# A change to a kernel

A Trainium2 kernel in raw Bass. Each change is traced through the code before it is run; then its result is given, and at the end why.

## The inputs

From the reference program:

~~~python
D_MODEL = 1024
BATCH = 1
SEQ = 256
DEPTH = 2
GRID_W = 64
N_Q_HEADS = 8
N_KV_HEADS = 2
HEAD_DIM = 64
Q_BLOCK = 128
ROPE_THETA = 10000.0
ATTN_WIDTH = N_Q_HEADS * HEAD_DIM
KV_WIDTH = N_KV_HEADS * HEAD_DIM
SGU_GROUPS = 8
SGU_WIDTH = 512
SGU_GROUP_DIM = SGU_WIDTH // SGU_GROUPS
SGU_CHUNK = 128
Q_END = ATTN_WIDTH
K_END = Q_END + KV_WIDTH
V_END = K_END + KV_WIDTH
Z_END = V_END + 2 * SGU_WIDTH
GA_END = Z_END + D_MODEL
IN_COLS = GA_END + D_MODEL
N_EXPERTS = 64
TOP_K = 8
N_GROUPS = 8
TOPK_GROUPS = 4
EXPERT_FF = 256
SHARED_FF = 256
ROUTED_SCALE = 2.5
MOE_BLOCK = 128
ALPHA = (2 * DEPTH) ** 0.25
BETA = (8 * DEPTH) ** -0.25
CTX_LEN = 256
N_MIXERS = 2
N_ATT = (DEPTH + 1) // 2
N_RWKV = DEPTH // 2
ATT_Q_HEADS = D_MODEL // HEAD_DIM
ATT_KV_HEADS = ATT_Q_HEADS // 4
ATT_GROUP = ATT_Q_HEADS // ATT_KV_HEADS
WINDOW = 128
BLOCK = 128
ROPE_BASE = 10000.0
RWKV_HEADS = D_MODEL // HEAD_DIM
DECAY_LORA = 64
ICLR_LORA = 64
GATE_LORA = 128
D_FF = 4 * D_MODEL
def setup_inputs(seed=0):
    out = dict(first_inputs(seed))
    for name, value in second_inputs(seed + 1).items():
        if name != "x":
            out[name + "_2"] = value
    return out
def setup_inputs(seed=0):
    import zlib
    import numpy as np
    out = dict(_drawn_inputs(seed))
    spreads = {}
    factors = {'q_scale': 8.0,
     'k_scale': 8.0,
     'sgu_ln_g': 8.0,
     'sgu_ln_b': 8.0,
     'b_spatial': 8.0,
     'w_branch_a': 2.785,
     'att_q_gain_2': 8.0,
     'att_k_gain_2': 8.0,
     'att_sink_2': 8.0,
     'rwkv_w1_2': 5.009,
     'rwkv_w2_2': 4.826,
     'rwkv_gn_g_2': 2.769,
     'rwkv_gn_b_2': 28.036}
    for name, (base, spread) in spreads.items():
        noise = np.random.default_rng([zlib.crc32(name.encode()), seed]).standard_normal(out[name].shape)
        drawn = base * np.exp(spread * noise) if base else spread * noise
        out[name] = jnp.asarray(drawn.astype(out[name].dtype))
    for name, factor in factors.items():
        out[name] = (out[name] * factor).astype(out[name].dtype)
    return out
~~~

## The kernel

This version passes the check below. Parts that the changes do not touch are left out, as marked.

~~~python
import math
from itertools import chain, groupby
from contextlib import ExitStack
import numpy as np
import concourse.bass as bass
from concourse import mybir
from concourse.alu_op_type import AluOpType as ALU
ACT = mybir.ActivationFunctionType
F32 = mybir.dt.float32
F32R = mybir.dt.float32r
AX = mybir.AxisListType.X
ALPHA = 4.0 ** 0.25
NRING = 5
NEXTRA = 7
NAPART = 4
NROUND = 7680
NAHEAD = 3
FORMS = {1: (128,), 2: (64, 64), 3: (64, 32, 32)}
PLAN = (2, 2, 3, 3, 3, 1, 2, 2, 3, 1, 3, 3, 3, 3, 1, 3, 2, 3, 3, 3, 3, 1, 3, 3, 2, 3)
FIRST = (16, 17, 18, 19)
NR = len(PLAN)
NQ = NR // 2
# ... lines 23 to 34 left out
ARENA = 35144
EXPM05 = math.exp(-0.5)
class Values:
    def __init__(self):
        self.known, self.counting = {}, True
    def __getitem__(self, key):
        return self.known.get(key, (None, 1)) if self.counting else self.known[key]
    def last(self, *keys):
        return max((self[k] for k in keys), key=lambda x: x[1])
class Signal:
    def __init__(self, sem, at):
        self.sem, self.at, self.n = sem, at, 0
    def __call__(self, key=None, by=1):
# ... lines 48 to 55 left out
class Banks:
    def __init__(self, tiles):
        self.tiles, self.of = tiles, {}
        self.restart()
    def restart(self):
        self.freed, self.turn, self.among = [() for _ in self.tiles], 0, range(8)
    def take(self, key, *freed):
        i = self.among[self.turn % len(self.among)]
        self.turn += 1
        return self.hold(i, key, *freed)
    def hold(self, i, key, *freed):
        old, self.freed[i], self.of[key] = self.freed[i], freed, self.tiles[i]
        return self.tiles[i], old
class Slots:
    def __init__(self, tiles, places, landed):
        self.places, self.tiles, self.landed, self.of, self.at = places, tiles, landed, {}, {}
        self.restart()
    def restart(self):
        self.used, self.turn, self.size = [() for _ in self.tiles], 0, NRING
    def take(self, key, used):
        i = self.turn % self.size
        self.turn = i + 1
        old, self.used[i], self.of[key], self.at[key] = self.used[i], used, self.tiles[i], self.places[i]
        return i, self.tiles[i], old
# ... lines 80 to 88 left out
class ScalarSteps:
    def __init__(self, e, done):
        self.e, self.done = e, done
    def act(self, out, in_, func, key=None, bias=0.0, scale=1.0, accum=None):
        more = {} if accum is None else {"accum_out": accum}
        self.e.wait_ge(*self.done.now())
        self.e.activation(out, in_, func, bias=bias, scale=scale, **more).then_inc(*self.done(key))
    def cp(self, out, in_, key=None):
        self.act(out, in_, ACT.Copy, key)
    def fma(self, out, in_, scale, bias, key=None):
        self.act(out, in_, ACT.Identity, key, bias=bias, scale=scale)
class VectorSteps:
    def __init__(self, e, done):
        self.e, self.done = e, done
    def tt(self, out, a, b, op, key=None):
        self.e.wait_ge(*self.done.now())
        self.e.tensor_tensor(out, a, b, op).then_inc(*self.done(key))
    def stt(self, out, a, s, b, op0, op1, key=None):
        self.e.wait_ge(*self.done.now())
        self.e.scalar_tensor_tensor(out, a, s, b, op0, op1).then_inc(*self.done(key))
    def ts(self, out, a, s1, s2, op0, op1, key=None):
# ... lines 110 to 112 left out
    def fma(self, out, in_, scale, bias, key=None):
        self.ts(out, in_, scale, bias, ALU.mult, ALU.add, key)
    def red(self, out, a, op, key=None):
        self.e.wait_ge(*self.done.now())
        self.e.tensor_reduce(out, a, AX, op).then_inc(*self.done(key))
    def rcp(self, out, a, key=None):
        self.e.wait_ge(*self.done.now())
        self.e.reciprocal(out, a).then_inc(*self.done(key))
    def cp(self, out, a, key=None):
        self.e.wait_ge(*self.done.now())
        self.e.tensor_copy(out, a).then_inc(*self.done(key))
    def ms(self, out, value, key=None):
        self.e.wait_ge(*self.done.now())
        self.e.memset(out, value).then_inc(*self.done(key))
    def top8(self, out, a, key=None):
        self.e.wait_ge(*self.done.now())
        self.e.max(out, a).then_inc(*self.done(key))
    def drop8(self, out, vals, a, imm, key=None):
        self.e.wait_ge(*self.done.now())
        self.e.match_replace(out, vals, a, imm).then_inc(*self.done(key))
    def bns(self, out, a, key=None):
        self.e.wait_ge(*self.done.now())
        self.e.bn_stats(out, a).then_inc(*self.done(key))
    def bna(self, out, a, key=None):
        self.e.wait_ge(*self.done.now())
        self.e.bn_aggr(out, a).then_inc(*self.done(key))
    def scan(self, out, a, b, key=None):
# ... lines 140 to 148 left out
    ins = None
    for i, (a, b) in enumerate(pairs):
        ins = pe.matmul(out, a, b, start=start and i == 0, stop=stop and i == len(pairs) - 1)
    return ins
def program(nc, D, out):
    ctx = ExitStack()
    with ctx:
        def sb(name, n):
            return ctx.enter_context(nc.sbuf_tensor(name, [128, n], F32))
        at = Values()
        signals, reached = [], {}
        def signal(name):
            signals.append(Signal(ctx.enter_context(nc.semaphore(name)), at))
            return signals[-1]
        with nc.sbuf_tensor("rounded", [128, NROUND], F32R) as rounded:
            pass
        arena = sb("arena", ARENA + NRING * 2048)
        XS = sb("XS", 2048)
        ident = sb("ident", 128)
        ones = sb("ones", 128)
        eps5 = sb("eps5", 1)
        eps6 = sb("eps6", 1)
        epsg = sb("epsg", 1)
        cond = sb("cond", 8 * 4)
        condr = sb("condr", 8 * 32)
        mod1 = sb("mod1", 2 * 32)
        mod2 = sb("mod2", 2 * 96)
# ... lines 176 to 181 stand in the diff
        flags = ctx.enter_context(nc.sbuf_tensor("flags", [128, 320], mybir.dt.int32))
        psum = Banks([ctx.enter_context(nc.psum_tensor(f"ps{i}", [128, 512], F32)) for i in range(8)])
# ... lines 184 to 187 left out
        made = signal("pe_made")
        acted = signal("act_did")
        formed = signal("dve_did")
        filled = signal("pool_did")
# ... lines 192 to 196 left out
        tiles = [arena[:, o:o + 2048] for o in place]
        weights = Slots(tiles, place, [signal(f"landed{i}") for i in range(NRING + NEXTRA)])
        VO = D["voff"]
# ... lines 200 to 202 left out
        mv2 = mod2[:, :].rearrange("p (l v k s) -> p l v k s", l=2, v=6, k=8)
        XC = gates
        X = [XS[:, :].rearrange("p (k t) -> p k t", k=8), XC[:, :].rearrange("p (k t) -> p k t", k=8)]
# ... lines 206 to 209 left out
        def vec(name, n=8):
            o = VO[name]
            return vecs[:, o:o + n]
        def keep_warm(pe, b, n):
            for _ in range(n):
                pe.matmul(b[:, 0:256], ident[:, :], condr[:, 0:256], start=True, stop=True)
# ... lines 216 to 222 left out
        def load(sp, key, used, src, parts=None, also=()):
# ... lines 224 to 230 left out
            sp.dma_start(dst, src).then_inc(*weights.landed[i](key, 16))
        def freed(pe, old):
            for key in old:
                reach(pe, *at[key])
        def reach(pe, sem, n):
            if reached.get(sem, 0) < n:
                pe.wait_ge(sem, n)
                reached[sem] = n
# ... lines 239 to 251 left out
        def partial_dve(dve, do, n):
# ... lines 253 to 256 left out
            for k in (2 * q, 2 * q + 1):
                src = w[:, k % 2 * 1024:k % 2 * 1024 + 1024]
# ... lines 259 to 277 left out
        def mods_dve(dve, do, u):
            l, v = VECTORS[u]
            dve.wait_ge(*at["mod sums", u])
            if v in (2, 5):
                dve.wait_ge(*at["gate bias", l, v])
# ... lines 283 to 306 left out
        def later_dve(dve, do, i):
            for m in range(len(LATER_AT)):
                if LATER_AT[m] == i:
# ... lines 310 to 312 left out
                    if q == 0 and w > 1:
                        dve.wait_ge(*at["later rows", w - 2])
                    for k in (2 * q, 2 * q + 1):
                        src = piece[:, k % 2 * 1024:k % 2 * 1024 + 1024]
# ... lines 317 to 322 left out
        def later_mods_pe(pe, i):
            for w in range(len(LATER)):
                if ROWS_AT[w] == i:
# ... lines 326 to 333 left out
                    ins.then_inc(*made(("later rows", w)))
# ... lines 335 to 342 left out
        def later_mods_dve(dve, do, i):
            for w in range(len(LATER)):
                if ROWS_AT[w] == i:
                    dve.wait_ge(*at["later rows", w])
# ... lines 347 to 349 left out
                if TURNS_AT[w] == i:
                    l, v = LATER[w]
                    view = psum.of["later turned", w][:, 0:256].rearrange("p (c j s r) -> p j c s r", c=2, j=4, s=2)[:, :, :, :, 0]
                    bias = vecs[:, VO[f"b2_{l}"] + v * 8:VO[f"b2_{l}"] + v * 8 + 8].rearrange("p (j c) -> p j c", c=2)
# ... lines 354 to 357 left out
        class Pump:
            def __init__(self, opens, closes=None):
                self.opens, self.closes, self.open, self.next = opens, closes, None, 0
# ... lines 361 to 377 left out
        def pe_pump(pe):
            def opens(n, blk, l, v, q):
# ... lines 380 to 387 left out
                ins.then_inc(*made(("ada rows", n)))
# ... lines 389 to 398 left out
        def dve_pump(dve):
            do = VectorSteps(dve, formed)
            def opens(n, blk, l, v, q):
                if n > 1:
                    dve.wait_ge(*at["ada turned", n - 2])
                dve.wait_ge(*at["ada rows", n])
# ... lines 405 to 419 left out
        def turned_pe(pe, l, which, ready):
# ... lines 421 to 424 left out
            if l or which:
                keep_warm(pe, psum.of["turned", l, which, 0], 7 if which else 14)
                spare, old = psum.take(("turned warm", l, which))
# ... lines 428 to 452 left out
        LN = [small[:, 16:40].rearrange("p (t s c) -> p t s c", t=2, s=2), small[:, 48:52].rearrange("p (t c) -> p t c", t=2),
# ... lines 454 to 490 left out
            def __init__(self, name, spans, q, k, v, PP, PT, RR, out, mask=None, sinks=None):
                self.name, self.spans, self.q, self.k, self.v, self.out = name, spans, q, k, v, out
                self.mask, self.sinks, self.n = mask, sinks, len(spans) // 2
                w = 256 * max(spans)
                self.P = [PP[:, i * w:i * w + w] for i in range(8)]
                self.PT = [[[p[:, (g * 2 + x) * 512:(g * 2 + x) * 512 + 512] for x in range(2)] for g in range(max(spans))]
                           for p in PT]
                self.RR = [RR[:, i * 512:i * 512 + 512] for i in range(2)]
                self.top, self.low, self.sums, self.rest = (small[:, o:o + 64] for o in (200, 264, 328, 392))
# ... lines 500 to 640 left out
        def attend_act(act, H):
            do, name = ScalarSteps(act, acted), H.name
            for i in range(H.n + 2):
                for x in range(2):
                    h = 2 * i + x
                    for t in range(2):
                        if i < H.n:
# ... lines 648 to 652 left out
                            do.act(H.weights_of(h, t), H.scores_of(h, t), ACT.Exp, (name, "p", h, t), bias=H.low[:, n:n + 1],
                                   scale=0.125, accum=H.sums[:, n:n + 1])
# ... lines 655 to 672 left out
        def ended(eng, name, *others):
            for other in others:
                eng.wait_ge(*at["end", name, other])
# ... lines 676 to 678 left out
        class MixerMemory:
            def __init__(self):
                (self.hT, self.PQ, self.PQt, self.Z, self.GS, self.qT, self.kT, self.oaT, self.obT, self.yT,
                 self.PP, self.PT, self.gain, self.tabs, self.sg, self.sbv, self.lg, self.lb, self.ws, self.TM) = carve(
                    0, 2048, 1536, 1280, 2048, 4096, 1024, 512, 1024, 1024, 2048, 8 * 256, 2 * 512, 640, 256,
                    512, 512, 1024, 1024, 1024, 1536)
                self.hv = self.hT.rearrange("p (k t) -> p k t", k=8)
                self.PQv = self.PQ.rearrange("p (t n) -> p t n", t=2)
                self.Zv = self.Z.rearrange("p (t n) -> p t n", t=2)
                self.GSv = self.GS.rearrange("p (m t) -> p m t", m=16)
                self.q4 = self.PQv[:, :, 0:640].rearrange("p t (h d) -> p t h d", h=10)
                self.t4 = self.PQt.rearrange("p (t h d) -> p t h d", t=2, h=10)
                self.tb = self.tabs.rearrange("p (c t d) -> p c t d", c=2, t=2)
                self.g3 = self.gain.rearrange("p (h d) -> p h d", h=10)
                self.qv = self.qT.rearrange("p (a t) -> p a t", a=4)
                self.kv = self.kT.rearrange("p (a t) -> p a t", a=2)
                self.oav = self.oaT.rearrange("p (a t) -> p a t", a=4)
                self.obv = self.obT.rearrange("p (c t) -> p c t", c=4)
                self.yv = self.yT.rearrange("p (c t) -> p c t", c=8)
                self.wsv = self.ws.rearrange("p (g i) -> p g i", g=8)
        M = MixerMemory()
# ... lines 700 to 717 left out
        def gate_bias(pool, l, v):
            if l:
                ended(pool, ("mixer" if v == 2 else "moe", 0), "dve")
            pool.dma_start(gate[v // 3], D["b_gate"][l][(v // 3) * 1024:(v // 3) * 1024 + 1024].partition_broadcast(128)) \
                .then_inc(*tables[f"gate_bias_{v}"](("gate bias", l, v), 16))
# ... lines 723 to 743 left out
        def mixer_pe(pe, pump, l):
# ... lines 745 to 786 left out
            for a in range(3):
                b, old = psum.take(("qkT", l, a), ("qkT out", l, a))
                freed(pe, old)
                for s in range(2):
                    for t in range(2):
                        if a < 2:
                            src = M.q4[:, t, 4 * a + 2 * s:4 * a + 2 * s + 2, :].rearrange("p h d -> p (h d)")
                        else:
                            src = M.TM[:, t * 256 + s * 128:t * 256 + s * 128 + 128]
# ... lines 796 to 872 left out
        def mixer_dve(dve, pump, l):
# ... lines 874 to 912 left out
            dve.wait_ge(*at["sgu root", l])
# ... lines 914 to 956 left out
        class ExpertMemory:
            def __init__(self):
                (self.hT, self.lg, self.lb, xe0, xe1, self.HA, self.HX, sw0, sw1, self.Gt, self.GtR, self.sc, self.sl,
                 self.mk, self.gt, self.gm, self.gs, self.sid, self.order, self.scaled) = carve(
# ... lines 961 to 966 stand in the diff
                self.mkT, self.GtT = xe1[0:64, 0:256], xe1[0:64, 256:512]
                self.keys, self.moved, self.at = xe1[0:64, 512:576], xe1[0:64, 576:640], xe1[0:64, 640:642]
# ... lines 969 to 980 left out
        E = ExpertMemory()
        ACC = 4
        def over(eng, done, l, block):
# ... lines 984 to 990 left out
            with eng.Else():
                if n:
                    eng.wait_ge(done.sem, n)
                eng.sem_inc(done.sem, done.n - n)
# ... lines 995 to 1002 left out
        def rounds(l):
            for p in range(-1, NR):
                Q = (p + 3) // 2 if p % 2 else (p + 2) // 2
                ks = (range(4) if p % 2 else range(4, 8)) if Q < NQ else ()
                yield p, p + 1 if p < NR - 1 else None, Q, ks
        def moe_pool(pool, l):
            ended(pool, ("mixer", l), "pe", "act", "dve")
            pool.dma_start(E.order, D["order"]).then_inc(*tables["order"](("order", l), 16))
            pool.dma_start(E.lg, D["ln2_g"][l].partition_broadcast(128)).then_inc(*tables["moe"](None, 16))
            pool.dma_start(E.lb, D["ln2_b"][l].partition_broadcast(128)).then_inc(*tables["moe"](("moe", l), 16))
        def expert_rows(eng, name, l, e, first=FIRST):
# ... lines 1014 to 1037 left out
        def moe_pe(pe, l):
# ... lines 1039 to 1065 left out
            pe.matmul(b[:, n:2 * n], ones[:, :], E.mk[:, o:o + n], start=False, stop=True).then_inc(*made(("first places", l)))
# ... lines 1067 to 1112 left out
            def places():
# ... lines 1114 to 1120 left out
                pe.matmul(b[:, 128:192], ones[:, :], E.mk[:, 64:128], start=False, stop=True).then_inc(*made(("places", l)))
            for p, new, Q, ks in rounds(l):
# ... lines 1123 to 1228 left out
                def add(nh):
                    reach(pe, *at["yl", l, p, nh])
                    for t in range(2):
                        for y_ in (E.YH, E.YL):
                            ins = pe.matmul(psum.tiles[ACC + t * 2 + nh][:, :], E.ST[p % 2][:, t * 128:t * 128 + 128],
# ... lines 1234 to 1239 stand in the diff
                    if ks:
                        gather(Q, ks[2 * nh], 2 + nh)
# ... lines 1242 to 1246 left out
        def moe_act(act, l):
# ... lines 1248 to 1253 left out
            act.wait_ge(*at["ln", ("mixer", l), 1])
# ... lines 1255 to 1263 left out
            def gather(Q, k):
                act.wait_ge(*at["xe", l, Q, k - k % 2])
                do.fma(E.XE[Q % 2][:, k * 256:k * 256 + 256],
                       psum.of["xe", l, Q, k - k % 2][:, k % 2 * 256:k % 2 * 256 + 256],
                       mod1[:, o + 8 + k:o + 9 + k], mod1[:, o + k:o + k + 1], ("xe out", l, Q, k))
# ... lines 1269 to 1274 stand in the diff
                        y = slice(nh * 512, nh * 512 + 512)
                        do.cp(E.YH[:, y], E.YF[:, y], ("yh", l, p, nh))
                if new is not None:
# ... lines 1278 to 1290 left out
                if new == LATE:
                    act.wait_ge(*at["flags", l])
# ... lines 1293 to 1298 stand in the diff
            for r in (2 * Q, 2 * Q + 1):
                for w, same in groupby(zip(places_of(r), columns_of(r)), lambda c: c[1][1] - c[1][0]):
# ... lines 1301 to 1308 left out
        def moe_dve(dve, l):
# ... lines 1310 to 1401 left out
            for p, new, Q, ks in rounds(l):
# ... lines 1403 to 1410 left out
                if p >= 0:
                    for nh in range(2):
                        dve.wait_ge(*at["yd", l, p, nh])
                        if p:
# ... lines 1415 to 1420 stand in the diff
                        do.tt(E.YL[:, y], E.YF[:, y], f32(E.YH[:, y]), ALU.subtract, ("yl", l, p, nh))
                if new is not None:
# ... lines 1423 to 1449 left out
            dve.wait_ge(*at["moe", l])
            for nh in range(2):
                dve.wait_ge(*at["added", l, NR - 1, nh])
                for t in range(2):
                    do.bns(LN[0][:, t, nh, :], psum.tiles[ACC + t * 2 + nh][:, :])
                    if nh:
                        ln_stats(do, ("moe", l), t)
# ... lines 1457 to 1468 stand in the diff
            freed(pe, old)
            reach(pe, *at[key, "squared", s])
            group(pe, b[:, 0:256], [(ones[:, :], sq[:, k, :]) for k in range(8)]).then_inc(*made((key, "squares", s)))
        def norm_act(act, do, key, l, which, s, sq, R, AB, dst_of, *waits):
            x = X[s]
            for w in waits:
                act.wait_ge(*w)
            do.act(sq, x, ACT.Square, (key, "squared", s))
            norm_root(act, do, key, s, R)
            norm_scale(act, do, key, l, which, s, sq, AB, dst_of)
        def norm_root(act, do, key, s, R):
            act.wait_ge(*at[key, "squares", s])
            do.act(R, psum.of[key, "squares", s][:, 0:256], ACT.Sqrt, (key, "root", s), bias=eps6[:, 0:1],
                   scale=1.0 / 1024)
        def norm_scale(act, do, key, l, which, s, sq, AB, dst_of):
            ab = AB[:, s * 8:s * 8 + 8]
            act.wait_ge(*at[key, "scaled", s])
            for k in range(1, 8, 2):
                do.fma(dst_of(s, k), sq[:, k, :], ab[:, k:k + 1], mv2[:, l, 3 * which, k, s:s + 1], (key, "normed", s, k))
        def norm_dve(dve, do, key, l, which, s, sq, R, AB, dst_of):
            norm_factor(dve, do, key, l, which, s, R, AB)
            norm_rest(dve, do, key, l, which, s, sq, R, AB, dst_of)
        def norm_factor(dve, do, key, l, which, s, R, AB):
            ab = AB[:, s * 8:s * 8 + 8]
            do.stt(ab, mv2[:, l, 3 * which + 1, :, s], 1.0, vec(f"n{which + 1}g{l}"), ALU.add, ALU.mult)
            dve.wait_ge(*at[key, "root", s])
# ... lines 1495 to 1500 left out
        def eighths_act(act, do, key, l, which, streams, m, added):
# ... lines 1502 to 1509 left out
            for k in range(1, 8, 2):
                for s in streams:
                    act.wait_ge(*at[key, "scaled", s, k // 2])
                    do.fma(m.dst_of(s, k), m.sq[s][:, k, :], m.AB[:, s * 8 + k:s * 8 + k + 1],
                           mv2[:, l, 3 * which, k, s:s + 1], (key, "normed", s, k))
        def eighths_pe(pe, key, streams, m):
            banks = []
# ... lines 1517 to 1520 left out
            for k in range(8):
                for s, b in zip(streams, banks):
                    reach(pe, *at[key, "squared", s, k])
                    ins = pe.matmul(b[:, 0:256], ones[:, :], m.sq[s][:, k, :], start=k == 0, stop=k == 7)
                    if k == 7:
                        ins.then_inc(*made((key, "squares", s)))
        def eighths_dve(dve, do, key, l, which, streams, m):
            for s in streams:
                norm_factor(dve, do, key, l, which, s, m.Rs[s], m.AB)
            for q in range(4):
                f = slice(2 * q, 2 * q + 2)
                for s in streams:
                    do.tt(m.sq[s][:, f, :], X[s][:, f, :], bc(m.Rs[s], 1, 2), ALU.mult, (key, "scaled", s, q))
                for s in streams:
                    k = 2 * q
                    do.fma(m.dst_of(s, k), m.sq[s][:, k, :], m.AB[:, s * 8 + k:s * 8 + k + 1],
                           mv2[:, l, 3 * which, k, s:s + 1], (key, "normed", s, k))
        def normed(eng, key, s):
            eng.wait_ge(*at[key, "normed", s, 6])
            eng.wait_ge(*at[key, "normed", s, 7])
# ... lines 1541 to 1550 left out
        class MlpMemory:
            def __init__(self, nseg):
# ... lines 1553 to 1559 left out
                else:
                    tokens, sq, rs, ab, x, ring, left, temps, rows, spread, diag = (
# ... lines 1562 to 1580 left out
            def dst_of(self, s, k):
                j, e = k // 2, k % 2
                part = self.raw[j // self.per][:, e, :, j % self.per, :]
                return part[:, s, :] if self.n == 256 else part
# ... lines 1585 to 1668 left out
        def rows_pe(pe, n):
# ... lines 1670 to 1680 left out
            ins.then_inc(*made(("rows", n)))
# ... lines 1682 to 1712 left out
        def mlp_act(act, l, nseg, before):
# ... lines 1714 to 1716 left out
            def squares(i):
# ... lines 1718 to 1732 left out
            if l:
                for n in range(6):
                    act.wait_ge(*at["rows", n])
# ... lines 1736 to 1783 left out
        def left_dve(dve, do, l, q):
# ... lines 1785 to 1787 left out
            dve.wait_ge(*at["squared", l, j + 1])
# ... lines 1789 to 1794 left out
        def tokens_dve(dve, do, l, nseg):
            m = MLP[l]
            for s in range(nseg):
                dve.wait_ge(*at[("mlp", l), "normed", s, 7])
# ... lines 1799 to 1816 left out
        def mlp_dve(dve, pump, l, nseg, before):
# ... lines 1818 to 1860 left out
            else:
                for t, h, c in ((0, 1, c12), (1, 0, c21)):
                    dve.wait_ge(*at["rows out", 2 + 2 * t + h])
                    do.tt(c, c, m.spread[h], ALU.mult)
                    do.tt(m.rows[t][h], c, m.rows[t][h], ALU.add, ("row", t, h))
        def rows_pool(pool):
            do, m, (c11, _, _, c22) = VectorSteps(pool, filled), MLP[1], results(1)
            pool.wait_ge(*at["rows out", 5])
# ... lines 1869 to 1872 left out
        def rows_sp(sp):
            for t, h in ((0, 0), (1, 1), (0, 1), (1, 0)):
                sp.wait_ge(*at["row", t, h])
# ... lines 1876 to 1879 left out
        class AttentionMemory:
            def first(self, h):
                return 1 - h // 16
            def __init__(self):
                (self.hT, self.PQ, self.tm, self.qT, self.kT, self.PP, self.PT, self.gain, self.tabs, own, self.mask, self.sk,
                 self.R, self.AB, self.TM) = carve(
                    0, 4096, 6144, 5120, 4096, 2048, 4096, 1024, 128, 256, 512, 512, 16, 256, 16, 2048, end=ARENA - 4096)
# ... lines 1887 to 1893 stand in the diff
                self.t4 = self.tm.rearrange("p (t h d) -> p t h d", t=4, h=20)
                self.tb = self.tabs.rearrange("p (c t d) -> p c t d", c=2, t=2)
                self.own = own.rearrange("p (m c t d) -> p m c t d", m=2, c=2, t=2)
                self.qv = v8(self.qT)
                self.kv = self.kT.rearrange("p (a t) -> p a t", a=4)
                self.ov = v8(self.oT)
                self.mk = self.mask.rearrange("p (t n) -> p t n", t=2)
# ... lines 1901 to 1906 stand in the diff
                                           B.first(h) * 256 + t * 128:B.first(h) * 256 + t * 128 + 128],
                         lambda h: B.kv[64 * (h % 2):64 * (h % 2) + 64, h % 16 // 4, B.first(h) * 256:512],
                         lambda h, c: B.PQv[:, B.first(h) * 2 + c, 1280 + 64 * (h % 16 // 4):1344 + 64 * (h % 16 // 4)],
                         B.PP, (B.tm[:, 0:2048], B.tm[:, 2048:4096]), B.PT,
                         lambda j: B.ov[:, j % 4 * 2:j % 4 * 2 + 2, B.first(4 * j) * 256:B.first(4 * j) * 256 + 256], B.mk, B.sk)
        def attention_pool(pool):
            ended(pool, ("moe", 1), "pe")
            pool.dma_start(B.gain, D["gain2"].partition_broadcast(128)).then_inc(*tables["attention"](None, 16))
# ... lines 1915 to 1920 stand in the diff
            load(sp, "ctx", ("columns", 1, 3), D["ctx"].rearrange("(t p) n -> p t n", p=128), 2)
            for i in QKV:
                load(sp, ("wqkv", i), ("qkv", i, 1), D["wqkv"][i])
            weights.size = NRING
            for _ in range(32):
# ... lines 1926 to 1945 stand in the diff
                        ins = pe.transpose(b[:, kk * 256 + t * 128:kk * 256 + t * 128 + 128], sv[:, t, k * 128:k * 128 + 128],
                                           ident[:, :])
                ins.then_inc(*made(("columns", s, k2)))
# ... lines 1949 to 1967 stand in the diff
                b, old = psum.take(("qkv", i, t), ("qkv out", i, t))
                freed(pe, old)
# ... lines 1970 to 1973 left out
                ins.then_inc(*made(("qkv", i, t)))
            for a in TURNS:
# ... lines 1976 to 1978 left out
                for t in range(4):
                    if a < 8:
                        src = B.q4[:, t, 2 * a:2 * a + 2, :].rearrange("p h d -> p (h d)")
                    else:
                        src = B.TM[:, t * 512 + (a - 8) * 128:t * 512 + (a - 8) * 128 + 128]
# ... lines 1984 to 1990 left out
            def projected(mt, s, *done):
# ... lines 1992 to 1995 left out
                c = mt % 2 * 128
# ... lines 1997 to 2002 stand in the diff
                    projected(OUT_AT.index((i, x)), 1, "context")
# ... lines 2004 to 2009 left out
        def attention_act(act):
            do = ScalarSteps(act, acted)
            act.wait_ge(*at["yf", 1, NR - 1, 1])
# ... lines 2013 to 2029 stand in the diff
                           ("qkv squares", i, t))
                do.cp(B.PQv[:, t, i * 256:i * 256 + 256], psum.of["qkv", i, t][:, 0:256], ("qkv out", i, t))
# ... lines 2032 to 2035 left out
            for a in TURNS[1::2]:
                act.wait_ge(*at["qkT 2", a])
                do.cp(B.qv[:, a, :] if a < 8 else B.kv[:, a - 8, :], psum.of["qkT 2", a][:, :], ("qkT 2 out", a))
            attend_act(act, b_heads())
            end("attention", "act", acted)
        def attention_dve(dve, pump):
# ... lines 2042 to 2054 stand in the diff
                return (w_[:, :, :, 0, :], w_[:, :, :, 1, :]) if n == 2 else (w_[:, :, 0, :], w_[:, :, 1, :])
            dve.wait_ge(*at["attention"])
            do.ts(B.sk, B.sk, -1.0, None, ALU.mult, None)
            for m in range(2):
                g = B.gain[:, 64 * m:64 * m + 64]
                do.tt(B.own[:, m, 0], B.tb[:, 0], bc(g, 1, 2), ALU.mult)
                for n in range(2):
# ... lines 2062 to 2067 stand in the diff
                ss = sums_of(i, t)
                dve.wait_ge(*at["qkv squares", i, t])
                do.red(ss, y, ALU.add, ("head sums", i, t))
                dve.wait_ge(*at["qkv out", i, t])
# ... lines 2072 to 2078 left out
                dve.wait_ge(*at["head root", i, t])
                do.rcp(ss, ss)
                do.tt(x, x, bc(ss, 2, 64), ALU.mult, ("roped 2", i, t) if i < 4 else None)
                if i == 4:
                    do.cp(B.TM[:, t * 512:t * 512 + 512].rearrange("p (g r d) -> p g r d", g=4, r=2), bc(x, 2, 2),
                          ("roped 2", 4, t))
            for a in TURNS[0::2]:
# ... lines 2086 to 2091 stand in the diff
                    dve.wait_ge(*at["attended", mt, 1])
# ... lines 2093 to 2098 stand in the diff
            end("attention", "dve", formed)
        READS = (0, 0, 256), (1, 64, 256), (1, 0, 64)
        READ_AT = 3, 1, 0
        PARTS = slice(128, 256), slice(0, 128)
        class ScanMemory:
            def __init__(self):
# ... lines 2105 to 2132 left out
            def dst_of(self, s, k):
                return self.h[:, k, :]
# ... lines 2135 to 2141 left out
        R = ScanMemory()
        class ScanBuffers:
            def __init__(self, d):
                (AR, BK, C, Ep, pc, GB, GK, GL0, GL1, Xn, Xt, Y, BN, KN, VN) = carve(
                    R.base + d * 9240, 1024, 1024, 512, 520, 16, 1024, 1024, *[512] * 8)
                self.AR, self.BK, self.GB, self.GK = (
                    a.rearrange("p (a e t) -> p a e t", a=8, e=2) for a in (AR, BK, GB, GK))
                self.GL = [v8(GL0), v8(GL1)]
                self.Xn, self.Xt, self.Y, self.C = (v8(a) for a in (Xn, Xt, Y, C))
                self.BKN, self.VU = [v8(BN), v8(KN)], [v8(VN), self.C]
                self.T, self.U1 = self.GL[0], self.Xn
                self.Ep = v8(Ep)
                self.after, self.until = (self.Ep[:, :, d:d + 64], self.Ep[:, :, 1 - d:65 - d])
                self.pc = [pc[:, i * 8:i * 8 + 8] for i in range(2)]
                c0 = d * 512
                self.mG = R.cs[:, c0:c0 + 128].rearrange("p (e t) -> p e t", e=2)
                self.level = [R.cs[:, c0 + 128 + 64 * i:c0 + 192 + 64 * i] for i in range(6)]
                self.I = R.cs[:, 1024:1088]
# ... lines 2160 to 2212 left out
        def features_pe(pe, s):
            def lora(name, src, m, n, low, nd):
# ... lines 2215 to 2219 left out
                group(pe, b[0:n, 0:256], [(w[:, k, :], src[:, k, :]) for k in range(8)]).then_inc(*made(("low " + name, s)))
# ... lines 2221 to 2250 left out
            ins.then_inc(*made(("kk sums", s)))
# ... lines 2252 to 2277 left out
        def spread_pe(pe, key, rows, ready, warm=0):
# ... lines 2279 to 2289 left out
        def spread_dve(dve, do, key, dst, done=None):
# ... lines 2291 to 2303 left out
        def features_act(act, s, before):
# ... lines 2305 to 2324 left out
            act.wait_ge(*at["kk sums", s])
# ... lines 2326 to 2365 left out
        def mix(do, s, m, dst, ks=range(8)):
# ... lines 2367 to 2962 left out
        def root_act(act, do, r):
            act.wait_ge(*at["var sums", r])
            do.act(R.var[r], banked(r, psum.of["var sums", r], 1)[:, 0, :], ACT.Sqrt, ("var root", r), bias=epsg[:, 0:1],
                   scale=1.0 / 64)
# ... lines 2967 to 3100 left out
            def root_act(self, act, do, part):
                act.wait_ge(*at["half squares", part])
                do.act(self.m.Rs[0][:, PARTS[part]], psum.of["half squares", part][:, 0:128], ACT.Sqrt, ("half root", part),
                       bias=eps6[:, 0:1], scale=1.0 / 1024)
# ... lines 3105 to 3294 left out
        weights.fresh = None
        for engine in (sync, tensor, scalar, vector, pool):
            engine(rehearsal)
        at.counting = False
# ... lines 3299 to 3321 left out
    I = {k: np.asarray(v) for k, v in I.items()}
# ... lines 3323 to 3383 left out
    bias = 63.0 - np.arange(64)
    bias[list(FIRST)] = 2.0 ** 20 * (len(FIRST) - np.arange(len(FIRST)))
# ... lines 3386 to 3391 left out
    row, col = (t // 64 - 2).astype(np.float32), (t % 64 - 32).astype(np.float32)
# ... lines 3393 to 3465 left out
~~~

## The check

Each version is built for the chip and then run in the instruction-level simulator with its race detector on. The run must end, and the outputs must be finite and agree with the reference within bounds. A version can fail by a data race, a semaphore race, a deadlock, NaN or inf, wrong values, a read of memory that it has not written, or a refusal by the build. The simulator fills memory that was never written with NaN and refuses most reads of bytes that still belong to an earlier tile.

## Change 1, to the kernel above

~~~diff
--- before.py
+++ after.py
@@ -176,6 +176,7 @@
         vecs = sb("vecs", D["vecs"].shape[1])
         stage = sb("stage", 2 * 256)
         halves = sb("halves", 64)
+        norms = sb("norms", 24)
         small = sb("small", 512)
         routing = sb("routing", 832)
         gates = sb("gates", 2 * 1024)
@@ -961,6 +962,8 @@
                     NROUND, 2048, 1024, 1024, 2048, 2048, 1024, 1024, 512, 512, 130, 130, 128, 128, 128, 256, 16, 128, 128,
                     353, 128, end=ARENA - NEXTRA * 2048)
                 self.YF = arena[:, 5120:6144]
+                o = NROUND + 2048 + 1024 + 1024 + 2048 + 2048
+                self.last = arena[:, o:o + 2048]
                 self.rank_at, self.key_row, self.caps, self.iota = (
                     self.order[:, i:j] for i, j in ((0, 64), (64, 128), (128, 192), (192, 320)))
                 self.key_col, self.index = self.order[:, 320:321], self.order[:, 321:353]
@@ -1234,6 +1237,8 @@
                                             y_[:, nh * 512:nh * 512 + 512], start=p == 0 and y_ is E.YH,
                                             stop=p == NR - 1 and y_ is E.YL)
                     ins.then_inc(*made(("added", l, p, nh)))
+                if l and p == NR - 1:
+                    SCALED[1].columns_pe(pe, range(4))
                 if p >= 0:
                     add(0)
                 for nh in range(2):
@@ -1269,6 +1274,10 @@
             for k in (0, 1, 4, 5):
                 gather(0, k)
             for p, new, Q, ks in rounds(l):
+                if l and p == NR - 1:
+                    act.wait_ge(*at["ctx"])
+                    SCALED[1].root_act(act, do)
+                    SCALED[1].diagonal_act(act, do)
                 if p >= 0:
                     for nh in range(2):
                         act.wait_ge(*at["yf", l, p, nh])
@@ -1293,6 +1302,8 @@
                     over(act, over_act, l, block)
                 for k in ks[0:2]:
                     gather(Q, k)
+            if l:
+                SCALED[1].normed_act(act, do, range(8))
             ln_act(act, do, ("moe", l))
             end(("moe", l), "act", acted)
         def alike(Q):
@@ -1415,6 +1426,8 @@
                             dve.wait_ge(*at["added", l, p - 1, nh])
                         do.stt(E.YF[:, nh * 512:nh * 512 + 512], psum.of["yd", l, p, nh][:, :], E.ws[p % 2], gate[1][:, nh * 512:nh * 512 + 512],
                                ALU.mult, ALU.mult, ("yf", l, p, nh))
+                        if l and p == NR - 1 and nh == 0:
+                            SCALED[1].factors_dve(dve, do)
                     for nh in range(2):
                         y = slice(nh * 512, nh * 512 + 512)
                         dve.wait_ge(*at["yh", l, p, nh])
@@ -1457,12 +1470,12 @@
             for t in range(2):
                 for nh in range(2):
                     f = slice(nh * 512, nh * 512 + 512)
-                    do.stt(E.hT[:, t * 1024 + nh * 512:t * 1024 + nh * 512 + 512], psum.tiles[ACC + t * 2 + nh][:, :],
+                    do.stt(E.last[:, t * 1024 + nh * 512:t * 1024 + nh * 512 + 512], psum.tiles[ACC + t * 2 + nh][:, :],
                            LN[1][:, t, 0:1], E.lg[:, f], ALU.subtract, ALU.mult, ("sum out", l, t * 2 + nh))
                 dve.wait_ge(*at["ln root", ("moe", l), t])
                 do.rcp(LN[2][:, t:t + 1], LN[2][:, t:t + 1])
                 f = slice(t * 1024, t * 1024 + 1024)
-                do.stt(XS[:, f], E.hT[:, f], LN[2][:, t:t + 1], E.lb, ALU.mult, ALU.add, ("ln", ("moe", l), t))
+                do.stt(XS[:, f], E.last[:, f], LN[2][:, t:t + 1], E.lb, ALU.mult, ALU.add, ("ln", ("moe", l), t))
             end(("moe", l), "dve", formed)
         def norm_pe(pe, key, s, sq, *waits):
             b, old = psum.take((key, "squares", s), (key, "root", s))
@@ -1887,7 +1900,7 @@
                 self.oT, = carve(ARENA - 4096, 4096)
                 self.sq = [v8(self.PP[:, s * 2048:s * 2048 + 2048]) for s in range(2)]
                 self.Rs = self.R, self.R
-                self.xT = self.qT[:, 0:2048]
+                self.xT = self.hT[:, 0:2048]
                 self.hv = v8(self.hT)
                 self.PQv = self.PQ.rearrange("p (t n) -> p t n", t=4)
                 self.q4 = self.PQv[:, :, 0:1280].rearrange("p t (h d) -> p t h d", h=20)
@@ -1901,6 +1914,46 @@
             def dst_of(self, s, k):
                 return self.hv[:, k, s * 256:s * 256 + 256]
         B = AttentionMemory()
+        class ScaledColumns:
+            def __init__(self, s):
+                self.s, self.AB, self.r = s, norms[:, s * 8:s * 8 + 8], norms[:, 16 + 2 * s:18 + 2 * s]
+                self.spare, self.diag = B.qT[:, 2560:3584], B.qT[:, s * 256:s * 256 + 256]
+            def rows(self, t):
+                rows = weights.of["ctx"] if self.s else XS
+                return rows[:, t * 1024:t * 1024 + 1024]
+            def root_act(self, act, do):
+                for t in range(2):
+                    do.act(self.spare, self.rows(t), ACT.Square, accum=self.r[:, t:t + 1])
+                do.act(self.r, self.r, ACT.Sqrt, ("row root", self.s), bias=eps6[:, 0:1], scale=1.0 / 1024)
+            def factors_dve(self, dve, do):
+                do.stt(self.AB, mv2[:, 0, 1, :, self.s], 1.0, vec("n1g0"), ALU.add, ALU.mult)
+                dve.wait_ge(*at["row root", self.s])
+                do.rcp(self.r, self.r, ("row factor", self.s))
+            def diagonal_act(self, act, do):
+                act.wait_ge(*at["row factor", self.s])
+                for t in range(2):
+                    do.act(self.diag[:, t * 128:t * 128 + 128], ident[:, :], ACT.Copy, ("diagonal", self.s) if t else None,
+                           scale=self.r[:, t:t + 1])
+            def columns_pe(self, pe, banks=None):
+                for k2 in range(4):
+                    key, out_ = ("scaled columns", self.s, k2), [("qkv", "normed", self.s, 2 * k2 + kk) for kk in range(2)]
+                    b, old = psum.take(key, *out_) if banks is None else psum.hold(banks[k2], key, *out_)
+                    freed(pe, old)
+                    reach(pe, *at["diagonal", self.s])
+                    for kk in range(2):
+                        for t in range(2):
+                            k = 2 * k2 + kk
+                            ins = pe.matmul(b[:, kk * 256 + t * 128:kk * 256 + t * 128 + 128],
+                                            self.rows(t)[:, k * 128:k * 128 + 128], self.diag[:, t * 128:t * 128 + 128],
+                                            start=True, stop=True)
+                    ins.then_inc(*made(key))
+            def normed_by(self, eng, do, ks):
+                for k in ks:
+                    eng.wait_ge(*at["scaled columns", self.s, k // 2])
+                    do.fma(B.dst_of(self.s, k), psum.of["scaled columns", self.s, k // 2][:, k % 2 * 256:k % 2 * 256 + 256],
+                           self.AB[:, k:k + 1], mv2[:, 0, 0, k, self.s:self.s + 1], ("qkv", "normed", self.s, k))
+            normed_act = normed_dve = normed_by
+        SCALED = [ScaledColumns(s) for s in range(2)]
         def b_heads():
             return Heads("att", [1] * 16 + [2] * 16,
                          lambda h, t: B.qv[64 * (h % 2):64 * (h % 2) + 64, h % 16 // 2,
@@ -1915,6 +1968,8 @@
             pool.dma_start(B.tabs, D["rope2"]).then_inc(*tables["attention"](None, 16))
             pool.dma_start(B.mask, D["mask"]).then_inc(*tables["attention"](None, 16))
             pool.dma_start(B.sk, D["sink"].partition_broadcast(128)).then_inc(*tables["attention"]("attention", 16))
+            pool.wait_ge(*at["columns out", 0, 3])
+            VectorSteps(pool, filled).cp(XS[:, :], B.xT, "x turned")
         def attention_sp(sp, pump):
             pump.until(1, 0, 0, 1, 2)
             weights.size = 7
@@ -1926,20 +1981,19 @@
                 pump()
             for i in range(4):
                 load(sp, ("w_o", i), ("attended", 2 * i + 1, 0), D["w_o"][i])
-        QKV = (4, 5, 0, 1, 2, 3)
+        QKV = (0, 1, 2, 3, 4, 5)
         BLOCKS = [(i, t) for i in QKV for t in (2, 3)] + [(i, t) for t in (0, 1) for i in QKV]
-        TURNS = (8, 9, 10, 11, 0, 1, 2, 3, 4, 5, 6, 7)
+        TURNS = (0, 1, 2, 3, 4, 5, 6, 7, 8, 9, 10, 11)
+        ROOT_BY, DIAGONAL_BY, COLUMNS_BY = (1, 2), (1, 3), (3, 2)
+        TURNED_AT = [(i, x) for i in range(2) for x in range(2)]
         def sums_of(i, t):
             o = 64 + t * 20 + i * 4
             return small[:, o:o + 4]
-        def turning_pe(pe, s, src, warm=0):
+        def turning_pe(pe, s, src, k2s=range(4)):
             sv = src.rearrange("p (t n) -> p t n", t=2)
-            for k2 in range(4):
+            for k2 in k2s:
                 b, old = psum.take(("columns", s, k2), ("columns out", s, k2))
                 freed(pe, old)
-                if k2 == 0 and warm:
-                    keep_warm(pe, b, warm)
-                    reach(pe, *at["ln", ("moe", 1), 1])
                 for kk in range(2):
                     for t in range(2):
                         k = 2 * k2 + kk
@@ -1949,19 +2003,11 @@
         def attention_pe(pe, pump):
             reach(pe, *at["ctx"])
             turning_pe(pe, 1, weights.of["ctx"])
-            b, old = psum.take(("qkv", "squares", 1), ("qkv", "root", 1))
-            freed(pe, old)
-            keep_warm(pe, b, 5)
-            for k in range(8):
-                reach(pe, *at["qkv", "squared", 1, k // 2])
-                ins = pe.matmul(b[:, 0:256], ones[:, :], B.sq[1][:, k, :], start=k == 0, stop=k == 7)
-            ins.then_inc(*made(("qkv", "squares", 1)))
-            turning_pe(pe, 0, XS[:, :], 12)
             pump.until(1, 0, 0, 1, 2)
             for i, t in BLOCKS:
-                if (i, t) == (5, 2):
-                    norm_pe(pe, "qkv", 0, B.sq[0])
-                if (i, t) == (4, 0):
+                if (i, t) == COLUMNS_BY:
+                    SCALED[0].columns_pe(pe)
+                if (i, t) == (0, 0):
                     normed(pe, "qkv", 0)
                 w = weights.of["wqkv", i].rearrange("p (k c) -> p k c", k=8)
                 reach(pe, *at["wqkv", i])
@@ -1997,6 +2043,8 @@
                 group(pe, b[:, 0:256], [(w[:, k, c:c + 128], B.ov[:, k, s * 256:s * 256 + 256]) for k in range(8)]) \
                     .then_inc(*made(("attended", mt, s)))
             def context_out(i, x):
+                if (i, x) in TURNED_AT:
+                    turning_pe(pe, 0, XS[:, :], [TURNED_AT.index((i, x))])
                 if (i, x) in OUT_AT:
                     for j in range(4):
                         reach(pe, *at["att", "o out", j])
@@ -2013,17 +2061,14 @@
             for k2 in range(4):
                 act.wait_ge(*at["columns", 1, k2])
                 do.cp(XC[:, k2 * 512:k2 * 512 + 512], psum.of["columns", 1, k2][:, :], ("columns out", 1, k2))
-                do.act(B.sq[1][:, 2 * k2:2 * k2 + 2, :], X[1][:, 2 * k2:2 * k2 + 2, :], ACT.Square, ("qkv", "squared", 1, k2))
-            norm_root(act, do, "qkv", 1, B.R)
-            for k in range(1, 8, 2):
-                act.wait_ge(*at["qkv", "scaled", 1, k // 2])
-                do.fma(B.dst_of(1, k), B.sq[1][:, k, :], B.AB[:, 8 + k:9 + k], mv2[:, 0, 0, k, 1:2], ("qkv", "normed", 1, k))
-            ended(act, ("moe", 1), "dve")
-            for k2 in (1, 3):
-                act.wait_ge(*at["columns", 0, k2])
-                do.cp(B.xT[:, k2 * 512:k2 * 512 + 512], psum.of["columns", 0, k2][:, :], ("columns out", 0, k2))
-            norm_act(act, do, "qkv", 0, 0, 0, B.sq[0], B.R, B.AB, B.dst_of, at["x turned"])
             for i, t in BLOCKS:
+                if (i, t) == ROOT_BY:
+                    ended(act, ("moe", 1), "dve")
+                    SCALED[0].root_act(act, do)
+                if (i, t) == DIAGONAL_BY:
+                    SCALED[0].diagonal_act(act, do)
+                if (i, t) == COLUMNS_BY:
+                    SCALED[0].normed_act(act, do, range(1, 8, 2))
                 act.wait_ge(*at["qkv", i, t])
                 if i != 5:
                     do.act(B.tm[:, t * 1280 + i * 256:t * 1280 + i * 256 + 256], psum.of["qkv", i, t][:, 0:256], ACT.Square,
@@ -2042,13 +2087,6 @@
             do = VectorSteps(dve, formed)
             ended(dve, ("moe", 1), "pe", "act")
             pump.until(1, 0, 0, 1, 2)
-            eighths_dve(dve, do, "qkv", 0, 0, [1], B)
-            for k2 in (0, 2):
-                dve.wait_ge(*at["columns", 0, k2])
-                do.cp(B.xT[:, k2 * 512:k2 * 512 + 512], psum.of["columns", 0, k2][:, :], ("columns out", 0, k2))
-            dve.wait_ge(*at["columns out", 0, 3])
-            do.cp(XS[:, :], B.xT, "x turned")
-            norm_dve(dve, do, "qkv", 0, 0, 0, B.sq[0], B.R, B.AB, B.dst_of)
             def halves(v):
                 n = len(v.shape) - 1
                 w_ = v.rearrange("p h (g e j) -> p h g e j", g=2, e=2) if n == 2 else v.rearrange("p (g e j) -> p g e j", g=2, e=2)
@@ -2062,6 +2100,10 @@
                     for t in range(2):
                         do.tt(halves(B.own[:, m, 1, t])[n], halves(B.tb[:, 1, t])[n], halves(g)[1 - n], ALU.mult)
             for i, t in BLOCKS:
+                if (i, t) == ROOT_BY:
+                    SCALED[0].factors_dve(dve, do)
+                if (i, t) == COLUMNS_BY:
+                    SCALED[0].normed_dve(dve, do, range(0, 8, 2))
                 if i == 5:
                     continue
                 x, y, m = B.q4[:, t, 4 * i:4 * i + 4, :], B.t4[:, t, 4 * i:4 * i + 4, :], i // 4
@@ -2086,6 +2128,10 @@
                 dve.wait_ge(*at["qkT 2", a])
                 do.cp(B.qv[:, a, :] if a < 8 else B.kv[:, a - 8, :], psum.of["qkT 2", a][:, :], ("qkT 2 out", a))
             def context_added(i, x):
+                if (i, x) in TURNED_AT:
+                    k2 = TURNED_AT.index((i, x))
+                    dve.wait_ge(*at["columns", 0, k2])
+                    do.cp(B.xT[:, k2 * 512:k2 * 512 + 512], psum.of["columns", 0, k2][:, :], ("columns out", 0, k2))
                 if (i, x) in OUT_AT:
                     mt = OUT_AT.index((i, x))
                     x = X[1][:, mt, :]
@@ -2093,6 +2139,7 @@
                     do.stt(x, psum.of["attended", mt, 1][:, 0:256], mv2[:, 0, 2, mt, 1:2], x, ALU.mult, ALU.add,
                            ("attention added", mt, "context"))
             attend_dve(dve, pump, b_heads(), context_added)
+            dve.wait_ge(*at["x turned"])
             for mt in range(8):
                 dve.wait_ge(*at["attended", mt, 0])
                 add_gated(do, 0, 0, mt, psum.of["attended", mt, 0], 1, ("attention added", mt))
~~~

### Trace

1. The diff, in order.
- `norms` adds 24 columns, of which two 8-wide `AB` and two 2-wide `r` use 20.
- `E.last` aliases `arena` from o = 7680+2048+1024+1024+2048+2048 = 15872 to 17920.
- moe_pe: for l=1, p=25, `columns_pe(pe, range(4))` holds banks 0–3 before `add(0)`.
- moe_act: waits ctx, runs root and diagonal at p=25, and applies all eight norms after the rounds.
- moe_dve: `factors_dve` runs after the first `yf`; the layer norm uses `E.last`.
- `B.xT` moves from qT to hT.
- `ScaledColumns` is new: buffers `spare`, `diag`, `norms`, and matmuls against a scaled diagonal.
- Pool waits `columns out, 0, 3` and copies xT to XS.
- QKV, TURNS and block milestones change. The old squares, norm matmuls and normalisations go.
- Turning of XS moves into `context_out`/`context_added`, and dve waits for `x turned` afterwards.

2. `norms`: AB is 0:8 and 8:16, r is 16:18 and 18:20. Nothing overlaps, and 96 bytes is small growth.

3. `E.last`. The carve after NROUND is hT 7680–9728, lg to 10752, lb to 11776, xe0 to 13824, xe1 to 15872, HA to 16896, HX to 17920. So `last` is exactly HA and HX. Could PE still be reading them? The writes follow `dve.wait_ge(*at["added", l, NR - 1, nh])`. Add reads `yl`, which follows the last down product, and matmuls complete in program order. The hidden values are dead.

4. Why hT was left: PQ is 4096–10240, 1536 per t. Act now writes PQ for (0,2) at 7168–7424 and (0,3) at 8704–8960 before its `ended(act, ("moe", 1), "dve")`. The old E.hT covered 8704; `last` does not. lg begins at 9728, so it is untouched. The tm writes at 12800–13056 and 14080–14336 lie in xe0/xe1, not in lg or lb. The third block is (1,2), where the wait for dve stands.

5. `spare` is qT+2560 = 15360+2560 = 17920 to 18944, exactly sw0 and sw1. `diag` for s=1 is 15616–15872, the tail of xe1. Is either live in round 25? Their uses are in omitted lines. NQ is 13, and at p=25 Q is 14, so `ks` is empty and no gather remains. The printed uses under the name xe1 stop at column 642; `diag` begins at 1792. `E.ws[1]` is read by dve in this round, and its location is not printed. That remains an open risk rather than a fault.

6. The moe-time normed writes: `B.dst_of(1, k)` is 512k+256 to 512k+512, within 0–4096. `YF` is at 5120. XE is two halves of 2048, and its place is not printed. XE was read in the up products of round 25, which PE issued earlier. Act waits for `scaled columns`, so those reads have completed. YH, YL and ST likely lie above 4096.

7. Deadlock in round 25? PE at `columns_pe` waits `diagonal`; act gives it after `row factor`; dve gives that after `yf` nh=0 and `row root`. Act gives `row root` before it waits for `yf`. dve needs `yd, 25, 0` and `added, 24, 0`. `add(0)` needs `yl, 25, 0`, which on dve stands behind both `yf` writes, hence both `yd` products. Nothing lies between the new call and `add(0)`, so both `yd` are issued before `columns_pe`. The bank waits on `yf` of nh=1 are also met: dve reaches it without PE.

8. Act waits for ctx. SP loads it after `pump.until` and into a slot released by earlier weight use. Round 25's last weight use is `yd`, already ahead of the new PE wait. The printed head of `attention_sp` has no wait for the end of moe. No printed cycle appears.

9. ctx reuse: its release key is `("columns", 1, 3)`. Act reads ctx in the Squares, PE waits `diagonal`, and only later runs turning. The release therefore follows both readers.

10. Banks 0–3: `hold` sets their release keys to the two normed keys of each bank. Act produces them before `ln_act`. The printed `take` returns those keys, so `turning_pe(1)` waits properly. Banks 4–7 hold the sums, and the new call avoids them.

11. Is mv2 ready for `factors_dve` in moe(1)? The old code read `mv2[:, 0, 1, :, 1]` after dve's `pump.until(1, 0, 0, 1, 2)`; the new read is before it. If that call still had v=0 or v=1 to produce, the read would meet unwritten columns. Pumps also run in the mixers (`mixer_dve(dve, pump, l)`), so the call may find nothing left to do. The progress of the pump and the LATER list are omitted. The act read of v=0 is ordered by `row factor` if the write is earlier. This stays the main doubt.

12. Values: r becomes sqrt(sum/1024+eps), then its reciprocal; the diagonal product gives rows transposed times 1/rms per token. Then AB and the shift apply, the same formula as before. Each matmul writes 128 columns with start and stop; columns are disjoint, nothing accumulates, and a later clear of bits does not change data. Square with accumulator, and a `[128,1]` scale, are ScalarE forms; the Trainium skill's ScalarE page allows per-partition scale pointers. Accumulator readers follow with a `done.now()` wait.

13. Stream 0. Blocks run (0,2),(0,3),(1,2),(1,3),(2,2),(2,3),(3,2). Root at (1,2) follows the end of dve's moe, so XS is final. dve makes factors at the start of (1,2); it passes (0,3) if act issues that head root in its own block, whose lines are omitted. Diagonal at (1,3), columns before (3,2). PE's XS read is ordered through `diagonal`. Odd k on act, even on dve; PE checks both through `normed` keys 6 and 7 before (0,0), each covering its engine's earlier writes. `diag` 15360–15616 is overwritten by qT only after later PE products.

14. Removed waits: `reach ln` in turning is replaced by the diagonal chain. `eighths_dve` and `norm_pe` go with their consumers.

15. XS turning: dve writes hT 0–2048 after `columns, 0, k2`, when all projections reading hT are complete in PE order. Pool waits `columns out, 0, 3`, the last of the four on dve. Transitively all XS readers are finished. Pool copies SBUF to SBUF, which is legal. dve waits `x turned` before `add_gated`. The bank rotation inside attention is omitted; each of the four takes has its dve release at the matching (i, x).

16. Weighing: no certain fault is printed. The riskiest new access is the early read of mv2 in `factors_dve`, closed only if earlier pumps made v=0 and v=1, which no printed line shows. Next are `spare` over sw0/sw1 and hT over the rounded area. The alignments to exact buffer edges, together with the closed wait chains, make a pass the forecast.

Verdict before the run: it passes the check (chance of passing: 73 in 100).

### Result

The version failed with a data race.

~~~text
PsumBankConflict: PSUM bank conflict (core 0): DVE READ(ps2) and the earlier Activation READ(ps2) both use PSUM bank 2, partitions 0-31, and nothing orders them: the earlier instruction is Activation instruction #438 and engine DVE is only synchronized with Activation instructions through #437.
Prior Instruction I-38288 : ACT Activation wait:S[act_did]>=437 out=[dt.float32@arena_set+512:[[45384, 128], [1, 256]]] in=[dt.float32@ps2_set+256:[[512, 128], [1, 256]], dt.float32@mod2_set+2:[[192, 128], [1, 1]], dt.float32@norms_set+1:[[24, 128], [1, 1]], 0] func=ActivationFunctionType.Identity  update:S[act_did]++1
Current Instruction I-45478 : DVE TensorScalarPtr wait:S[dve_did]>=1255 out=[dt.float32@arena_set:[[45384, 128], [1, 256]]] in=[dt.float32@ps2_set:[[512, 128], [1, 256]], dt.float32@norms_set:[[24, 128], [1, 1]], dt.float32@mod2_set:[[192, 128], [1, 1]]] op0=AluOpType.mult reverse0=False op1=AluOpType.add reverse1=False apply_transpose=False is_tensor_scalar_addr=False is_scalar_tensor_tensor=False is_tensor_tensor_scan=False negate_second_output=False  update:S[dve_did]++1
~~~

## Trying a fix

Activation #438 reads `ps2_set+256` with `norms_set+1` and writes `arena_set+512`: stream 0, k=1. The DVE instruction reads `ps2_set` with `norms_set`: k=0. `columns_pe` puts k = 2*k2 and 2*k2+1 in one bank, while the change gives `range(1, 8, 2)` to `normed_act` and `range(0, 8, 2)` to `normed_dve`. Both wait only for `scaled columns`, so two engines read bank 2, partitions 0-31, unordered. The Trainium skill's PSUM page counts read against read as a collision. All four banks share the slip; stream 1 has one reader. A repair must give each bank one reader: k 2, 3, 6, 7 to act and 0, 1, 4, 5 to dve, without a new wait between them. Keys 6 and 7 then cover act alone, so PE also needs key 5.

~~~diff
--- before.py
+++ after.py
@@ -2010,4 +2010,5 @@
                 if (i, t) == (0, 0):
                     normed(pe, "qkv", 0)
+                    reach(pe, *at["qkv", "normed", 0, 5])
                 w = weights.of["wqkv", i].rearrange("p (k c) -> p k c", k=8)
                 reach(pe, *at["wqkv", i])
@@ -2069,5 +2070,5 @@
                     SCALED[0].diagonal_act(act, do)
                 if (i, t) == COLUMNS_BY:
-                    SCALED[0].normed_act(act, do, range(1, 8, 2))
+                    SCALED[0].normed_act(act, do, (2, 3, 6, 7))
                 act.wait_ge(*at["qkv", i, t])
                 if i != 5:
@@ -2104,5 +2105,5 @@
                     SCALED[0].factors_dve(dve, do)
                 if (i, t) == COLUMNS_BY:
-                    SCALED[0].normed_dve(dve, do, range(0, 8, 2))
+                    SCALED[0].normed_dve(dve, do, (0, 1, 4, 5))
                 if i == 5:
                     continue
~~~

Each of the four banks now has one reader, and its two release keys come from that same engine, so `freed` still covers both halves. PE waits for dve through key 5 and for act through key 7 before block (0, 0). Every k is still written once, with no added space or act-to-dve wait. The remaining risk is a fault later in attention, in the `xT` turning or the Pool copy, that the conflict hid. Chance of passing: 83 in 100.

The patched version passed the check.

The run confirms the split by bank; the patched version was not run on a chip. The patch cures the fault and gives up only the parity split. "So PE also needs key 5" is not shown: over eight banks in turn, and if the left-out lines take no bank in between, the `take` of block (0, 0) returns the bank released by keys 4 and 5, and `freed` likely waits for both already. "A repair must give each bank one reader" is too strict: a wait that orders the two readers of each bank would also remove the conflict. No other printed place needs mending.

## Why change 1 failed

The deciding rule is in both the message and the Trainium skill's PSUM page: two engines may not use one bank and 32-partition quadrant at once, reads against reads and disjoint columns included. A shared producer orders each reader after PE, not against the other. Before the change these steps read `sq` in SBUF, where the rule does not apply. A chip would be harmed when the reads overlap: that page reports an error status and wrong data in colliding reads.

The trace in hindsight. Step 13 went wrong. It wrote "Odd k on act, even on dve" and then checked only that PE later waits for both engines through the `normed` keys. Step 12 noted disjoint columns, but only for the matmul writes; no step compared the two readers of one bank.

The printed `k // 2` in the bank key beside `range(1, 8, 2)` and `range(0, 8, 2)` shows the sharing. The old parity split was harmless because its inputs were SBUF: `norm_scale` reads `sq[:, k, :]` and `eighths_dve` reads `m.sq[s][:, k, :]`. The change moved those inputs to PSUM and kept the split.

Step 16 was wrong to say that "no certain fault is printed": the lines above print this one. It ranked `mv2` as the riskiest new access. The patched version leaves that read, `spare` and the hT region as the change placed them, and it passed, so the check found no fault in them.

To carry over. When a change moves a step's input from SBUF to PSUM while ScalarE and VectorE share the work by index, map each index to its bank: two engines in one bank and quadrant need an order between them even if both only read disjoint columns.
